# A change to a kernel

A Trainium2 kernel in raw Bass. Each change is traced through the code before it is run; then its result is given, and at the end why.

## The inputs

From the reference program:

~~~python
D_MODEL = 1024
BATCH = 1
SEQ = 256
DEPTH = 1
CONV_CH = D_MODEL // 2
CONV_K = 31
CONV_GROUPS = 8
POOL_CH = D_MODEL // 2
POOL_WINDOWS = (2, 4, 8, 16)
N_POOL_GROUPS = len(POOL_WINDOWS)
POOL_GROUP_CH = POOL_CH // N_POOL_GROUPS
POOL_GROUP_OUT = D_MODEL // N_POOL_GROUPS
N_BRANCH = 2
COL_A_VAL = CONV_CH
COL_A_GATE = 2 * CONV_CH
COL_POOL = 2 * CONV_CH + POOL_CH
COL_GATE_A = COL_POOL + D_MODEL
IN_COLS = COL_POOL + N_BRANCH * D_MODEL
D_FF = ((8 * D_MODEL // 3 + 127) // 128) * 128
FFN_K = 3
ALPHA = (2.0 * DEPTH) ** 0.25
BETA = (8.0 * DEPTH) ** -0.25
LN_EPS = 1e-5
N_MOD = 6
DEPTH_2 = 2
N_MIXERS = 3
GDN_DK = 128
GDN_DV = 128
GDN_HEADS = D_MODEL // GDN_DK
GDN_CONV = 4
GDN_CHUNK = 64
GDN_QK = GDN_HEADS * GDN_DK
GDN_V = GDN_HEADS * GDN_DV
GDN_IN = 2 * GDN_QK + 2 * GDN_V + 2 * GDN_HEADS
MOBA_DH = 128
MOBA_HEADS = D_MODEL // MOBA_DH
MOBA_BLOCK = 256
MOBA_TOPK = 3
MOBA_QBLOCK = 16
ROPE_THETA = 500000.0
ROPE_DIMS = MOBA_DH // 4
RET_DK = 256
def setup_inputs(seed=0):
    out = dict(first_inputs(seed))
    for name, value in second_inputs(seed + 1).items():
        if name != "x":
            out[name + "_2"] = value
    return out
def setup_inputs(seed=0):
    import zlib
    import numpy as np
    out = dict(_drawn_inputs(seed))
    spreads = {}
    factors = {'b_ada': 8.0,
     'b_dw_a': 8.0,
     'ln_a_g': 8.0,
     'ln_a_b': 49.013,
     'pool_scale': 8.0,
     'b_dw_f': 8.0,
     'a_norm_g_2': 22.712}
    for name, (base, spread) in spreads.items():
        noise = np.random.default_rng([zlib.crc32(name.encode()), seed]).standard_normal(out[name].shape)
        drawn = base * np.exp(spread * noise) if base else spread * noise
        out[name] = jnp.asarray(drawn.astype(out[name].dtype))
    for name, factor in factors.items():
        out[name] = (out[name] * factor).astype(out[name].dtype)
    return out
~~~

## The kernel

This version passes the check below. Parts that the changes do not touch are left out, as marked.

~~~python
from contextlib import ExitStack
import numpy as np
import concourse.bass as bass
from concourse import mybir
F = mybir.dt.float32
FR = mybir.dt.float32r
ALU = mybir.AluOpType
ACT = mybir.ActivationFunctionType
AX = mybir.AxisListType
P = 128
S = 256
D = 1024
NC = D // P
FF = 22
# ... lines 15 to 19 left out
RAW = 11
SPLIT = 5
# ... lines 22 to 41 left out
DELTA_TILES = [*range(8, 24), *range(8)]
# ... lines 43 to 80 left out
    plan, rows = [], [("ada", n) for n in range(16, 48)]
# ... lines 82 to 89 left out
PLAN = stream_plan()
PLAIN = [("up", 0), ("up", FF), ("up", 1)]
UNITS = [u for u in PLAN if u[0] != "ada" and u not in PLAIN]
UNIT = {u: j for j, u in enumerate(UNITS)}
# ... lines 94 to 99 stand in the diff
OUT_BANKS = {"x1": (1, 2, 3, 4), "h2": (4, 5, 2, 3), "x2": (2, 3, 0, 7)}
UP_BANKS = (6, 7, 0, 1)
DOWN_BANK = 2
class Ring:
    def __init__(self, first):
        self.n, self.out = 2, dict(first)
    def take(self, out_by):
        b = 4 + self.n % 4
        self.n += 1
        was, self.out[b] = self.out.get(b), out_by
        return b, was
def delta_order(do):
# ... lines 112 to 120 left out
    def tile(n, *between):
        for half in (0, 1):
            do["tile"](n, half)
            if len(between) > half and between[half]:
                for what in between[half]:
# ... lines 126 to 134 stand in the diff
            do["gsum"]()
        elif n == 6:
# ... lines 137 to 151 left out
    for k in range(2, 8):
# ... lines 153 to 158 left out
        elif k == 6:
            do["klen"]()
# ... lines 161 to 171 stand in the diff
    tile(14, [step], [step, then("solve", 0)])
    tile(15, [step, then("state", 0)], [step])
    tile(16, [step, then("carry", 0)], [step])
    tile(17, [step, then("vturn", 1), then("vturn", 3)], [then("solve", 2)])
    tile(18, [then("solve", 1)])
# ... lines 177 to 184 stand in the diff
    do["qk"](3)
    do["gsq"](2)
# ... lines 187 to 199 left out
SHARED = {"first_norm": ("xbn", "xmv", "xrs", "xstat", "xn_v", "xT_v"), "first_act": ("silu_c", "xsd", "xn_a", "xT_a"),
# ... lines 201 to 203 left out
          "rule_pe": ("kturn_mm", "kk", "P_mm", "T_mm", "TT_mm", "rv_mm", "vn_mm", "state_mm",
                      "carry_mm", "qss_mm", "qk", "o_mm", "gturn_mm"),
# ... lines 206 to 212 stand in the diff
class Marks:
# ... lines 214 to 220 left out
    def up(self, name, key=0):
        chain = SEM_OF.get(name, name)
        n = self.count[chain] = self.count.get(chain, 0) + 1
        if self.counting:
            assert (name, key) not in self.place, (name, key)
            self.place[name, key] = n
        assert self.place[name, key] == n, (name, key)
        return self.sem(name), 1
    def at(self, name, key=0):
        return self.sem(name), 1 if self.counting else self.place[name, key]
# ... lines 231 to 235 left out
    def wait_ge(self, sem, value):
        if self.passed.get(sem.name, 0) < value:
            self.passed[sem.name] = value
            self.g.wait_ge(sem, value)
class Counting:
    def wait_ge(self, sem, value):
        return self
    def then_inc(self, sem, value):
        return self
    def matmul(self, *a, **k):
        return self
    transpose = activation = tensor_tensor = tensor_scalar = scalar_tensor_tensor = tensor_copy = matmul
    tensor_reduce = reciprocal = stream_shuffle = tensor_tensor_reduce = memset = dma_start = bn_stats = bn_aggr = matmul
def program(nc, wts, head, vecs, csts, rows, xtok, xT, low_dram, inv_dram, out):
    with ExitStack() as ctx:
# ... lines 251 to 257 left out
        raw = sb("raw", [P, RAW, 1024])
        hi = sb("hi", [P, SPLIT, 1024], FR)
        lo = sb("lo", [P, SPLIT, 1024], FR)
        mod = sb("mod", [P, 48])
        ones = sb("ones", [P, 3, P])
        gap0 = sb("gap0", [P, 24])
        hh = sb("hh", [P, NC, S], FR)
        hl = sb("hl", [P, NC, S], FR)
# ... lines 266 to 269 left out
        crow = sb("crow", [P, D])
        xa = sb("xa", [P, NC, S])
        h = sb("h", [P, NC, S])
        B = [sb(f"B{i}", [P, NC, S]) for i in range(6)]
# ... lines 274 to 281 left out
        bank = [ctx.enter_context(nc.psum_tensor(f"ps{i}", [P, 512], F)) for i in range(8)]
        def V(name, i=0, n=1):
            return vec[:, VOFF[name] + i:VOFF[name] + i + n]
        def C(name, a=0, b=None):
            n = dict(CST)[name]
            return cst[:, COFF[name] + a:COFF[name] + (n if b is None else b)]
        ident, b_ada, c_col = first[:, 0:P], first[:, P:P + 48], first[:, P + 48:P + 56]
        marks = Marks(sem)
        up, at = marks.up, marks.at
        raws = [sem(f"s_raw{i}") for i in range(RAW)]
        s_vec, s_cst, s_x, s_out, s_first = sem("s_vec"), sem("s_cst"), sem("s_x"), sem("s_out"), sem("s_first")
        s_rows_in = sem("s_rows_in")
        s_xtok = [sem(f"s_xtok{c}") for c in range(2)]
        vec_in, cst_in, x_in, first_in = (s_vec, 16), (s_cst, 16), (s_x, 16), (s_first, 16)
# ... lines 296 to 322 left out
        yh, yl = hh[:, 4:8, :], hl[:, 4:8, :]
        qb, kb, vb = B[2], B[3], B[4]
# ... lines 325 to 330 stand in the diff
        beta, gg, gcol, nbeg, klen, ex, ax, rl, egc, kdec = (smv(o) for o in (0, 16, 32, 48, 64, 96, 112, 128, 144, 160))
# ... lines 332 to 339 left out
        kss, ks, qss, mo, ocf = (smv(o) for o in (176, 192, 208, 224, 240))
# ... lines 341 to 350 left out
            return bank[OUT_BANKS[nid][k // 2]][:, (k % 2) * S:(k % 2) * S + S]
# ... lines 352 to 358 stand in the diff
        ss = Z[:, 3072:4096].rearrange("p (g i s) -> p g i s", g=2, i=4)
# ... lines 360 to 366 left out
        ofin = h[:, :, :].rearrange("p a b -> p (a b)").rearrange("p (c n) -> p c n", c=2)
        nt = B[0][:, :, :].rearrange("p a b -> p (a b)").rearrange("p (c n) -> p c n", c=2)
        half_ev = ev[:, :, :].rearrange("p a b -> p (a b)").rearrange("p (c n) -> p c n", c=2)
        row_gb = B[2][:, :, :].rearrange("p a b -> p (a b)").rearrange("p (r n) -> p r n", r=2)
        fst, fmv, frs, fnm = (sm[:, a:b].rearrange("p (c n) -> p c n", c=2) for a, b in ((0, 24), (24, 28), (28, 30), (30, 32)))
# ... lines 372 to 380 left out
        xt = B[4][:, :, :].rearrange("p a b -> p (a b)").rearrange("p (c n) -> p c n", c=2)
        xh = B[5]
        yt = B[2][:, :, :].rearrange("p a b -> p (a b)").rearrange("p (c n) -> p c n", c=2)
        xst, xmv, xrs, xnm = sm[:, 0:24].rearrange("p (c n) -> p c n", c=2), sm[:, 24:28], sm[:, 28:30], sm[:, 30:31]
# ... lines 385 to 388 left out
        def sync(g, s):
# ... lines 390 to 392 left out
            for i in range(len(PLAN)):
# ... lines 394 to 399 left out
                if i >= RAW:
                    kind, n = PLAN[i - RAW]
                    if kind == "ada":
                        s.wait_ge(*at("ada", n))
# ... lines 404 to 410 stand in the diff
                    g.dma_start(B[2][:, :, :].rearrange("p a b -> p (a b)"), rows).then_inc(s_rows_in, 16)
                for what, q in DELTA_AT.get(PLAN[i][1], ()) if PLAN[i][0] == "gdn" else ():
# ... lines 413 to 426 left out
                    else:
                        s.wait_ge(s_inv, 16)
# ... lines 429 to 435 stand in the diff
        def gpsimd(g, s):
            g.memset(idle[:, :].bitcast(F), 1.0).then_inc(*up("fill", "idle"))
# ... lines 438 to 452 left out
            g.tensor_tensor(w_half, v[:, :, 0:64], v[:, :, 64:128], ALU.add).then_inc(*up("w_norm", "half"))
            s.wait_ge(*at("w_norm", "half"))
# ... lines 455 to 460 stand in the diff
                for _ in range(n):
                    g.matmul(bank[b][:, 0:S], idle[:, 0:P], idle[:, :], start=True, stop=True, skip_group_check=True)
# ... lines 463 to 467 left out
            def tile(kind, n, b, h_of, free=None, between=None):
                j = UNIT[kind, n]
# ... lines 470 to 476 stand in the diff
                        s.wait_ge(*at("hl", (h_of, part_of(k), 1)))
# ... lines 478 to 484 left out
            def first_tiles(units, banks, h_of, frees=()):
                for f in frees:
                    s.wait_ge(*f)
                for k in range(8):
                    s.wait_ge(*at("hl", (h_of, k)))
# ... lines 490 to 496 stand in the diff
                            m.then_inc(*up("unit", j))
            def rows_in(kind, k, b0, xh, xl, made, first, last, frees=()):
                j = UNIT[kind, k]
# ... lines 500 to 506 stand in the diff
                              last)
                    if last and n in (1, 3, 5):
                        m.then_inc(*up("acc", (kind, n // 2)))
                m.then_inc(*up("unit", j))
            spin(16)
            s.wait_ge(*first_in)
            for k in range(8):
                m = g.matmul(bank[k // 4][:, (k % 4) * P:(k % 4) * P + P], c_col[:, k:k + 1].to_broadcast([P, P]), ident,
                             start=k % 4 == 0, stop=True, skip_group_check=True)
                if k % 4 == 3:
                    m.then_inc(*up("c_mm", k // 4))
            spin(24)
            for c in range(2):
                s.wait_ge(*at("xn_v" if c else "xn_a"))
                for k in range(8):
# ... lines 522 to 551 left out
            for n in range(8):
# ... lines 553 to 559 stand in the diff
# ... lines 560 to 600 left out
            def turn_out(nid, between=None):
                for half in range(2):
                    for c in range(2):
                        s.wait_ge(*at("norm_a" if half else "norm_v", (nid, c)))
                        for k in range(4 * half, 4 * half + 4):
                            if k > 5 and nid == "h2":
                                s.wait_ge(*at("norm_a", (nid, 1)))
                            m = g.transpose(turned_out(nid, k)[:, c * P:c * P + P], nt[:, c, k * P:k * P + P], ident)
                        if between and not half and not c:
                            between()
                    m.then_inc(*up("turned", (nid, half)))
# ... lines 612 to 654 left out
            def carry_in(y, k, cs=(0, 1)):
                for c in cs:
# ... lines 657 to 660 left out
                    g.matmul(bank[2 * c + k // 4][:, (k % 4) * P:(k % 4) * P + P], xa[:, k, c * P:c * P + P], ident,
                             is_transpose=True, start=k % 4 == 0, stop=False, skip_group_check=True)
# ... lines 663 to 669 stand in the diff
                    for n in range(2):
                        m = three(bank[2 * c + n][:, :], wh[:, n * 512:n * 512 + 512], wl[:, n * 512:n * 512 + 512],
# ... lines 672 to 677 stand in the diff
                    m.then_inc(*up("unit", j))
# ... lines 679 to 686 left out
            def tokens_unit(kind, nid, k, c):
# ... lines 688 to 694 stand in the diff
                              hh[:, k, v], hl[:, k, v], k == 0, k == 7, flip=True)
# ... lines 696 to 736 left out
            def ffn(kup, kdown, h_of):
# ... lines 738 to 756 left out
# ... lines 757 to 777 stand in the diff
# ... lines 778 to 787 left out
# ... lines 788 to 794 stand in the diff
                        s.wait_ge(*(at("capped", (0, n)) if c else at("conv4", 7)))
# ... lines 796 to 799 left out
                m.then_inc(*up("unit", j))
# ... lines 801 to 807 stand in the diff
# ... lines 808 to 813 left out
                m.then_inc(*up("rows", (c, q)))
# ... lines 815 to 828 stand in the diff
# ... lines 829 to 879 left out
            def qk(u):
                b = take_bank("attn", u)
                s.wait_ge(*at("qsilu", 2 * u + 1))
                for n in range(4):
                    hd, sl = 2 * u + n % 2, slice(n // 2 * P, n // 2 * P + P)
                    m = g.matmul(bank[b][:, n * P:n * P + P], kb[:, hd, sl], qb[:, hd, sl], start=n == 0, stop=True,
                                 skip_group_check=True)
                m.then_inc(*up("qk", u))
# ... lines 888 to 933 left out
# ... lines 934 to 940 stand in the diff
# ... lines 941 to 1021 left out
        def scalar(g, s):
# ... lines 1023 to 1029 left out
            def table(f):
                s.wait_ge(*at("fill", "one"))
                g.activation(dummy[:, n_table[0]:n_table[0] + 1], ones[:, 2, 0:1], f)
                n_table[0] += 1
# ... lines 1034 to 1037 left out
            for i in range(2):
                s.wait_ge(*at("c_mm", i))
                g.activation(crow[:, i * 512:i * 512 + 512], bank[i][:, :], ACT.Silu).then_inc(*up("silu_c", i))
            table(ACT.Sqrt)
            s.wait_ge(*at("fill", "eps2"))
            for c in range(2):
                s.wait_ge(*at("xmv", c))
                g.activation(xrs[:, c:c + 1], xmv[:, 2 * c + 1:2 * c + 2], ACT.Sqrt, bias=eps[:, 0:1]).then_inc(*up("xsd", c))
            s.wait_ge(*at("xstat"))
            g.activation(xt[:, 0, :], xt[:, 0, :], ACT.Identity, scale=xrs[:, 0:1], bias=xnm).then_inc(*up("xn_a"))
            for b in (0, 2):
                s.wait_ge(*at("xT_mm", b))
                g.activation(xh[:, 2 * b:2 * b + 2, :].rearrange("p a b -> p (a b)"), bank[4 + b][:, :],
                             ACT.Copy).then_inc(*up("xT_a", b))
            high(0)
            for k in range(8):
                s.wait_ge(*at("mod", ("sh1", k)))
                s.wait_ge(*(at("xT_v", k // 2) if k // 2 % 2 else at("xT_a", k // 2)))
                g.activation(hh[:, k, :], xh[:, k, :], ACT.Identity, scale=modcol("sc1")(k),
                             bias=modcol("sh1")(k)).then_inc(*up("hh", ("h1", k)))
                g.activation(h[:, k, :], xh[:, k, :], ACT.Identity, scale=modcol("sc1")(k),
                             bias=modcol("sh1")(k)).then_inc(*up("h_f", k))
                if k == 0:
                    high(1)
                high(2 * k + 2)
                high(2 * k + 3)
            def diagonals(n):
# ... lines 1065 to 1236 left out
                def deviation(c):
                    s.wait_ge(*at("tmv", (nid, c)))
                    g.activation(frs[:, c, :], fmv[:, c, 1:2], ACT.Sqrt, bias=eps[:, 2:3]).then_inc(*up("tsd", (nid, c)))
# ... lines 1240 to 1297 left out
            ffn("up", "down", True)
# ... lines 1299 to 1305 stand in the diff
                return core_bank.take(None)[0]
            def zparts(k):
                high(UNIT["gz", k] + AHEAD)
            def zsilu():
                for b in (2, 0, 1, 3):
                    s.wait_ge(*(at("z_mm", b) if b != 3 else at("unit", UNIT["gz", 7])))
                    g.activation(zt[:, b // 2, b % 2 * 512:b % 2 * 512 + 512], bank[b][:, :],
# ... lines 1313 to 1318 stand in the diff
                    g.activation(beta, pba[:, :, 0:8], ACT.Exp, scale=-1.0).then_inc(*up("softe", "beta"))
# ... lines 1320 to 1341 left out
                g.activation(kdec[:, 0, :], kdec[:, 0, :], ACT.Exp).then_inc(*up("kdec"))
# ... lines 1343 to 1348 stand in the diff
                g.activation(dst, dst, ACT.Silu).then_inc(*up(("ksilu", "vsilu", "qsilu")[n // 8], n % 8))
            def gdn_tile(n, half):
                t = DELTA_TILES[n]
# ... lines 1352 to 1358 stand in the diff
                             scale=V("a_conv", t * 4 + 3)).then_inc(*up("conv4_0", n))
# ... lines 1360 to 1365 stand in the diff
                    table(ACT.Exp)
# ... lines 1367 to 1412 left out
            def qk(u):
                take_bank()
                s.wait_ge(*at("qsilu", 2 * u + 1))
                if u > 1:
                    s.wait_ge(*at("qss_mm", u - 2))
                g.activation(qsq[:, u % 2], qb[:, 2 * u:2 * u + 2, :], ACT.Square).then_inc(*up("qsq", u))
# ... lines 1419 to 1422 left out
# ... lines 1423 to 1434 stand in the diff
# ... lines 1435 to 1446 left out
# ... lines 1447 to 1453 stand in the diff
# ... lines 1454 to 1524 left out
        def vector(g, s):
# ... lines 1526 to 1540 left out
            def low(j):
                if j < len(UNITS):
                    s.wait_ge(*at("hi", j))
                    g.tensor_tensor(lo[:, j % SPLIT, :], raw[:, PLACE[j] % RAW, :], hi[:, j % SPLIT, :].bitcast(F),
                                    ALU.subtract).then_inc(*up("lo", j))
                    for i in range(PLACE[j] + 1, PLACE[j + 1] if j + 1 < len(UNITS) else len(PLAN)):
                        if PLAN[i][0] == "ada" and j > 15 and i - PLACE[j] <= LATE.get(j, 9):
                            ada(i)
            def residual_gated(nid, b0, kind, gate, name, n_xs):
                s.wait_ge(*at("mod", name))
                for n in range(8):
                    s.wait_ge(*at("xs", (n_xs, n)))
                    s.wait_ge(*(at("unit", UNIT[kind]) if n > 5 else at("acc", (kind[0], n // 2))))
                    g.scalar_tensor_tensor(out=xa[:, n, :], in0=acc(b0, n), scalar=gate(n), in1=xs[:, n, :], op0=ALU.mult,
                                           op1=ALU.add).then_inc(*up("res", (nid, n)))
            for c in range(2):
                s.wait_ge(*xtok_in[c])
                for i in range(2):
                    g.bn_stats(xst[:, c, 6 * i:6 * i + 6], xt[:, c, 512 * i:512 * i + 512]).then_inc(*up("xbn", (c, i)))
                s.wait_ge(*at("xbn", (c, 1)))
                g.bn_aggr(xmv[:, 2 * c:2 * c + 2], xst[:, c, :].rearrange("p (i n) -> p i n", i=2)).then_inc(*up("xmv", c))
            s.wait_ge(*first_in)
            ada(0)
            for c in range(2):
                s.wait_ge(*at("xsd", c))
                g.reciprocal(xrs[:, c:c + 1], xrs[:, c:c + 1]).then_inc(*up("xrs", c))
                s.wait_ge(*at("xrs", c))
                if c == 0:
                    g.scalar_tensor_tensor(out=xnm, in0=xmv[:, 0:1], scalar=-1.0, in1=xrs[:, 0:1], op0=ALU.mult,
                                           op1=ALU.mult).then_inc(*up("xstat"))
                else:
                    g.tensor_scalar(xt[:, 1, :], xt[:, 1, :], xmv[:, 2:3], xrs[:, 1:2], ALU.subtract,
                                    ALU.mult).then_inc(*up("xn_v"))
            ada(1)
            for b in (1, 3):
                s.wait_ge(*at("xT_mm", b))
                g.tensor_copy(xh[:, 2 * b:2 * b + 2, :].rearrange("p a b -> p (a b)"),
                              bank[4 + b][:, :]).then_inc(*up("xT_v", b))
            for k in range(8):
                if k:
                    ada(4 * k)
                    ada(4 * k + 1)
                low(2 * k)
                s.wait_ge(*at("h_f", k))
                s.wait_ge(*at("hh", ("h1", k)))
                g.tensor_tensor(hl[:, k, :], h[:, k, :], hh[:, k, :].bitcast(F), ALU.subtract).then_inc(*up("hl", ("h1", k)))
                low(2 * k + 1)
            low(16)
            low(17)
            s.wait_ge(*at("fill", "pad"))
# ... lines 1591 to 1729 left out
                    g.tensor_tensor(hl[:, k, :], o[:, k, :], hh[:, k, :].bitcast(F), ALU.subtract).then_inc(*up("hl", (nid, k)))
# ... lines 1731 to 1873 left out
            def ba():
# ... lines 1875 to 1886 left out
                g.tensor_scalar(rl, ax, 0.0, None, ALU.max).then_inc(*up("soft", 1))
                s.wait_ge(*at("soft", 1))
                g.scalar_tensor_tensor(out=ex, in0=rl, scalar=-2.0, in1=ax, op0=ALU.mult, op1=ALU.add).then_inc(*up("soft", 2))
# ... lines 1890 to 1895 stand in the diff
                s.wait_ge(*at("soft", 3))
                g.scalar_tensor_tensor(out=gg, in0=ex, scalar=-1.0, in1=sm[:, 80:88].unsqueeze(1).to_broadcast([P, 2, 8]),
                                       op0=ALU.mult, op1=ALU.mult).then_inc(*up("gg"))
                g.tensor_scalar(beta, beta, 1.0, None, ALU.add).then_inc(*up("soft", 4))
                s.wait_ge(*at("soft", 4))
# ... lines 1901 to 1907 stand in the diff
# ... lines 1908 to 1917 left out
            def scales():
# ... lines 1919 to 1921 left out
                s.wait_ge(*at("ks", 2))
# ... lines 1923 to 1937 stand in the diff
                low(UNIT["gdn", DELTA_TILES[23]] + AHEAD)
            def convolve(n):
                t = DELTA_TILES[n]
                dst, b = (kb, vb, qb)[n // 8][:, n % 8, :], tile_bank(n)
                s.wait_ge(*at("conv4_0", n))
                for i in (2, 1, 0):
                    d = 3 - i
                    m = g.scalar_tensor_tensor(out=dst[:, d:], in0=bank[b][:, 0:S - d], scalar=V("a_conv", t * 4 + i),
                                               in1=dst[:, d:], op0=ALU.mult, op1=ALU.add)
                    m.then_inc(*(up("conv4", n) if i == 0 else up("conv4_t", (n, i))))
                    if i:
                        s.wait_ge(*at("conv4_t", (n, i)))
# ... lines 1950 to 1957 left out
                    g.tensor_scalar(ks, kss, NORM_EPS, None, ALU.add).then_inc(*up("ks", 0))
# ... lines 1959 to 1962 left out
                    g.tensor_tensor(ks, ks, beta, ALU.mult).then_inc(*up("ks", 2))
# ... lines 1964 to 2037 left out
            def qk(u):
                b, hs = take_bank(), slice(2 * u, 2 * u + 2)
                s.wait_ge(*at("qk", u))
                g.tensor_tensor(two(aT, u), by_two(b), gr[:, :, hs, :], ALU.mult).then_inc(*up("attn", u))
                v = qdec[:, hs, :]
                s.wait_ge(*at("rows_out", (1, u // 2)))
                s.wait_ge(*at("qsilu", 2 * u + 1))
                g.tensor_tensor(v, v, qb[:, hs, P:2 * P], ALU.mult).then_inc(*up("qdec", u))
# ... lines 2046 to 2081 left out
            def gout(k):
                if k < 6:
# ... lines 2084 to 2093 stand in the diff
            norm_tokens("x4", ("w20", FF - 1), veccol("ln2_g_2", 0), veccol("ln2_b_2", 0), UNIT["vt", 2])
# ... lines 2095 to 2162 left out
            norm_tokens("x5", ("bout", 7), veccol("ln1_g_2", 1), veccol("ln1_b_2", 1), UNIT["w13r1", 2])
# ... lines 2164 to 2171 stand in the diff
                s.wait_ge(*at("fmv", c))
# ... lines 2173 to 2178 left out
                g.scalar_tensor_tensor(out=fnm[:, c, :], in0=fmv[:, c, 0:1], scalar=-1.0, in1=frs[:, c, :], op0=ALU.mult,
# ... lines 2180 to 2190 stand in the diff
        block = ctx.enter_context(nc.Block())
# ... lines 2192 to 2209 left out
    tri = (i[:, None] <= i[None, :]).astype(np.float32)
# ... lines 2211 to 2252 left out
    ada = g["w_ada"][0].T.reshape(48, P, D)
# ... lines 2254 to 2270 left out
def kernel(**inputs):
# ... lines 2272 to 2287 left out
    between = [nc.dram_tensor(f"between{i}", (2, 8, 8, 16, 16), F, kind="Internal").ap() for i in range(2)]
# ... lines 2289 to 2291 left out
~~~

## The check

Each version is built for the chip and then run in the instruction-level simulator with its race detector on. The run must end, and the outputs must be finite and agree with the reference within bounds. A version can fail by a data race, a semaphore race, a deadlock, NaN or inf, wrong values, a read of memory that it has not written, or a refusal by the build. The simulator fills memory that was never written with NaN and refuses most reads of bytes that still belong to an earlier tile. The race detector takes semaphore waits and drains, with what follows from them, as order. Queue order serves between TensorE's matmuls and transposes, except in the row-tile case below; on another engine it does not order a compute instruction's write after an earlier compute instruction's read, whatever the distance. It also counts as data races, when nothing orders them, two engines on one PSUM bank and 32-partition quadrant, reads included; two matmuls from different row tiles of one tiling mode into one bank and quadrant; and two Pool instructions in which different Q7 cores both read or both write the same 16 partitions, the cores being counted from each operand's start partition. A wait on an engine's compute instruction covers its earlier compute instructions. Most reads of SBUF or PSUM bytes last written under another tensor's name are refused, padding included.

## Change 1, to the kernel above

~~~diff
--- before.py
+++ after.py
@@ -94,6 +94,9 @@
 PLACE = [PLAN.index(u) for u in UNITS]
 ADA_OF = ["sc1", "sh1", "g1", "sc2", "sh2", "g2"]
 AHEAD = SPLIT - 1
+BY_POOL = [UNIT["gdn", t] + AHEAD for t in DELTA_TILES[:8]]
+def lo_of(j):
+    return "lo_pool" if j in BY_POOL else "lo", j
 BY_TOKENS = ("x3", "x4", "x5")
 LATE = {UNIT["pw", 3]: 0}
 TOK_BANKS = {"x1": (2, 3, 4, 5), "h2": (5, 2, 1, 3), "x2": (6, 0, 7, 1)}
@@ -126,9 +129,9 @@
                     what()
     def then(name, *a):
         return lambda: do[name](*a)
-    do["ba"]()
+    do["soft"](0)
     for n in range(8):
-        tile(n, [then("soft", 0)] if n == 0 else ())
+        tile(n)
         if n == 2:
             do["soft"](1)
         elif n == 5:
@@ -161,11 +164,9 @@
     do["zsilu"]()
     tile(8)
     tile(9)
-    do["fill"](0)
-    tile(10)
-    do["turnT"](0)
+    tile(10, [then("fill", 0), then("turnT", 0)])
     do["fill"](1)
-    tile(11, [step], [step])
+    tile(11, [step, then("conv", 10)], [step])
     tile(12, [step], [step])
     do["turnT"](1)
     tile(13, [step], [step, then("vturn", 0), then("vturn", 2)])
@@ -177,8 +178,8 @@
     tile(19, [then("qk", 0)], [then("state", 1), then("qsum", 0)])
     tile(20, [then("carry", 1)], [then("qk", 1)])
     tile(21, [then("solve", 3)], [then("o", 0), then("qsum", 1)])
-    tile(22, [then("o", 1), then("gsq", 0)], [then("gsq", 1), then("gate", 0, 1)])
-    tile(23, [then("qk", 2), then("qsum", 2)], [then("conv"), then("gturn", 0), then("gturn", 1)])
+    tile(22, [then("o", 1), then("gsq", 0), then("gsq", 1)], [then("conv", 22), then("gate", 0, 1)])
+    tile(23, [then("qk", 2)], [then("conv", 23), then("qsum", 2), then("attn", 2), then("gturn", 0), then("gturn", 1)])
     do["last"]()
     do["o"](2)
     do["gout"](0)
@@ -206,7 +207,7 @@
           "rule_act": ("ksq", "kd", "klen", "rv", "state", "qsq", "osq", "osd", "gh"),
           "rule_dve": ("kss", "ks", "low", "inv", "turnT", "T", "TT", "P", "wd", "vn", "r1", "qss", "qdec", "attn", "oss", "orms", "ocf",
                        "gated", "gl"), "merge": ("gated_a", "merged", "merged_lo"),
-          "last_norm": ("fbn", "fmv", "fcent", "frs", "fnm", "fgain", "out_tok"), "last_act": ("fsd", "fa"),
+          "last_norm": ("fbn", "fmv", "fcent", "frs", "fnm", "fgain", "out_tok"), "last_pool": ("pgain", "out_pool"), "last_act": ("fsd", "fa"),
           "tok_norm": ("tbn", "tmv", "trs", "tnm", "norm_v"), "tok_act": ("tsd", "norm_a"), "f4_act": ("f4_gate", "f4_hi"),
           "f4_dve": ("f4", "f4_lo")}
 SEM_OF = {e: name for name, events in SHARED.items() for e in events}
@@ -325,6 +326,7 @@
         w_norm = crow[:, 0:256].rearrange("p (u k n) -> p u k n", u=2, k=8)
         w_half, w_sums = (crow[:, a:a + 2 * n].rearrange("p (u n) -> p u n", u=2) for a, n in ((256, 64), (512, 16)))
         w_quarter = crow[:, 384:448].rearrange("p (u n) -> p u n", u=2)
+        rows_ba = crow[0:16, 768:1024]
         raw_ba = Z[:, 5120:5184]
         pba = Z[:, 5184:5216].rearrange("p (c n) -> p c n", c=2)
         mean_ba = Z[:, 5216:5248].rearrange("p (c n) -> p c n", c=2)
@@ -352,7 +354,7 @@
         def tokens_by(v, c, q):
             return v[:, c, 4 * q:4 * q + 4].unsqueeze(2).to_broadcast([P, 4, P])
         def tile_bank(n):
-            return (4, 5, 6, 1, 4, 6, 5, 1)[n] if n < 8 else n % 3
+            return (4, 6, 1, 7, 5, 4, 6, 1)[n] if n < 8 else n % 3
         def by_two(b):
             return bank[b][:, :].rearrange("p (c i s) -> p c i s", c=2, i=2)
         zt = B[5][:, :, :].rearrange("p a b -> p (a b)").rearrange("p (c n) -> p c n", c=2)
@@ -404,7 +406,7 @@
                     elif (kind, n) in PLAIN:
                         s.wait_ge(*at("plain", PLAIN.index((kind, n))))
                     else:
-                        s.wait_ge(*at("lo", UNIT[kind, n]))
+                        s.wait_ge(*at(*lo_of(UNIT[kind, n])))
                 g.dma_start(raw[:, i % RAW, :], wts[i]).then_inc(raws[i % RAW], 16)
                 if PLAN[i] == ("w131", 8):
                     s.wait_ge(*at("scores", 7))
@@ -429,7 +431,7 @@
                         g.dma_start(tm_blk, inv_dram.rearrange("q n b i j -> (b i) (q n) j")).then_inc(s_tm, 16)
             for c in range(2):
                 for n in range(2):
-                    s.wait_ge(*at("out_tok", (c, n)))
+                    s.wait_ge(*(at("out_tok", (c, n)) if c or not n else at("out_pool")))
                     v = slice(512 * n, 512 * n + 512)
                     g.dma_start(out[c, :, v], ofin[:, c, v]).then_inc(s_out, 16)
             s.wait_ge(s_out, 64)
@@ -455,6 +457,16 @@
             g.tensor_tensor(w_quarter, w_half[:, :, 0:32], w_half[:, :, 32:64], ALU.add).then_inc(*up("w_norm", "quarter"))
             s.wait_ge(*at("w_norm", "quarter"))
             g.tensor_tensor(w_sums, w_quarter[:, :, 0:16], w_quarter[:, :, 16:32], ALU.add).then_inc(*up("w_norm", "sums"))
+            for j in BY_POOL:
+                s.wait_ge(*at("hi", j))
+                g.tensor_tensor(lo[:, j % SPLIT, :], raw[:, PLACE[j] % RAW, :], hi[:, j % SPLIT, :].bitcast(F),
+                                ALU.subtract).then_inc(*up("lo_pool", j))
+            v = ofin[:, 0, 512:1024]
+            s.wait_ge(s_rows_in, 16)
+            s.wait_ge(*at("fa", 0))
+            g.tensor_tensor(v, v, row_gb[:, 0, 512:1024], ALU.mult).then_inc(*up("pgain"))
+            s.wait_ge(*at("pgain"))
+            g.tensor_tensor(v, v, row_gb[:, 1, 512:1024], ALU.add).then_inc(*up("out_pool"))
         def tensor(g, s):
             def spin(n, b=7):
                 s.wait_ge(*at("fill", "pad"))
@@ -470,7 +482,7 @@
                 wh, wl = slot(j)
                 if free:
                     s.wait_ge(*free)
-                s.wait_ge(*at("lo", j))
+                s.wait_ge(*at(*lo_of(j)))
                 for k in range(8):
                     if h_of in BY_TOKENS:
                         s.wait_ge(*at("hl", (h_of, part_of(k), 0)))
@@ -490,7 +502,7 @@
                     for (kind, n), b in zip(units, banks):
                         j = UNIT[kind, n]
                         wh, wl = slot(j)
-                        s.wait_ge(*at("lo", j))
+                        s.wait_ge(*at(*lo_of(j)))
                         m = three(bank[b][:, 0:S], wh[:, k * P:k * P + P], wl[:, k * P:k * P + P], hh[:, k, :],
                                   hl[:, k, :], k == 0, k == 7)
                         if k == 7:
@@ -500,7 +512,7 @@
                 wh, wl = slot(j)
                 for f in frees:
                     s.wait_ge(*f)
-                s.wait_ge(*at("lo", j))
+                s.wait_ge(*at(*lo_of(j)))
                 s.wait_ge(*made)
                 for n in range(8):
                     m = three(acc(b0, n), wh[:, n * P:n * P + P], wl[:, n * P:n * P + P], xh, xl, first and n % 2 == 0,
@@ -553,7 +565,7 @@
                 if n == 2:
                     j = UNIT["pool", 0]
                     wh, wl = slot(j)
-                    s.wait_ge(*at("lo", j))
+                    s.wait_ge(*at(*lo_of(j)))
                     for i in range(8):
                         s.wait_ge(*(at("gate_a", (1, 3, 7)[i // 2]) if i < 6 else at("yb", 1)))
                         s.wait_ge(*at("pooled", i // 2))
@@ -663,7 +675,7 @@
             def rows_out_of(kind, k, xh, xl, made, cs, last, between=None):
                 j = UNIT[kind, k]
                 wh, wl = slot(j)
-                s.wait_ge(*at("lo", j))
+                s.wait_ge(*at(*lo_of(j)))
                 s.wait_ge(*made)
                 for c in cs:
                     v = slice(c * P, c * P + P)
@@ -672,6 +684,8 @@
                                   xh[:, v], xl[:, v], False, last, flip=True)
                         if between and n == 0:
                             between()
+                        if last and kind == "w21" and n == 0:
+                            m.then_inc(*up("last_mm", c))
                     if last:
                         m.then_inc(*(up("unit", j) if c else up("tok", kind)))
                 if 1 in cs and not last:
@@ -688,7 +702,7 @@
                 j = UNIT[kind, k]
                 wh, wl = slot(j)
                 v = slice(c * P, c * P + P)
-                s.wait_ge(*at("lo", j))
+                s.wait_ge(*at(*lo_of(j)))
                 s.wait_ge(*at("hl", (nid, part_of(k), c)))
                 for n in range(2):
                     m = three(bank[2 * c + n][:, :], wh[:, n * 512:n * 512 + 512], wl[:, n * 512:n * 512 + 512],
@@ -757,21 +771,21 @@
                 down(FF - 2)
                 down(FF - 1)
             ffn("up", "down", "h2")
-            def ba(c, *ks):
-                s.wait_ge(*at("w_norm", "sums"))
-                for k in ks:
-                    s.wait_ge(*at("res", ("x2", k)))
-                    m = g.matmul(bank[5][:, c * 16:c * 16 + 16], xa[:, k, c * P:c * P + P], w_norm[:, 0, k, :],
-                                 start=c == 0 and k == 0, stop=k == 7, skip_group_check=True)
-                if c and k == 7:
-                    m.then_inc(*up("ba"))
             turn_in("x2", lambda k: at("res", ("x2", k)))
-            ba(0, *range(8))
-            g.matmul(bank[5][:, 32:64], ones[:, 2, :], w_sums.rearrange("p u n -> p (u n)"), start=False, stop=True,
+            s.wait_ge(*at("w_norm", "sums"))
+            for k in range(8):
+                s.wait_ge(*at("res", ("x2", k)))
+                m = g.matmul(bank[5][0:16, 0:S], w_norm[:, 0, k, :], xa[:, k, :], start=k == 0, stop=k == 7, skip_group_check=True)
+            m.then_inc(*up("ba"))
+            turn_out("x2")
+            g.matmul(bank[5][:, S + 32:S + 64], ones[:, 2, :], w_sums.rearrange("p u n -> p (u n)"), start=False, stop=True,
                      skip_group_check=True)
-            ba(1, *range(5))
-            turn_out("x2", lambda: ba(1, 5, 6, 7))
-            core_bank = Ring({4: ("conv4", 4), 5: ("conv4", 6), 6: ("conv4", 5), 7: ("gcum", 0)})
+            s.wait_ge(*at("rows_ba"))
+            for c in range(2):
+                m = g.matmul(bank[5][:, S + c * 16:S + c * 16 + 16], rows_ba[:, c * P:c * P + P], ident[0:16, 0:16], is_transpose=True,
+                             start=False, stop=True, skip_group_check=True)
+            m.then_inc(*up("ba_tok"))
+            core_bank = Ring({4: ("conv4", 5), 5: ("conv4", 4), 6: ("conv4", 6), 7: ("conv4", 3)})
             def take_bank(*out_by):
                 b, was = core_bank.take(out_by)
                 s.wait_ge(*at(*was))
@@ -788,7 +802,7 @@
             def z(k):
                 j = UNIT["gz", k]
                 wh, wl = slot(j)
-                s.wait_ge(*at("lo", j))
+                s.wait_ge(*at(*lo_of(j)))
                 for b in (2, 0, 1, 3) if k else (0, 2, 3, 1):
                     c, n = b // 2, b % 2
                     if k == 0 and b:
@@ -801,7 +815,7 @@
             def gsum():
                 s.wait_ge(*at("gg"))
                 for c in range(2):
-                    m = g.matmul(bank[7][:, c * 8:c * 8 + 8], C("tri"), gg[:, c, :], start=c == 0, stop=True,
+                    m = g.matmul(bank[0][:, c * 8:c * 8 + 8], C("tri"), gg[:, c, :], start=c == 0, stop=True,
                                  skip_group_check=True)
                 m.then_inc(*up("gsum"))
             def rows(c, q):
@@ -815,14 +829,15 @@
             def gdn_tile(n, half):
                 if n < 3:
                     if (n, half) == (0, 0):
-                        s.wait_ge(*at("raw_ba"))
-                        first_tiles([("gdn", t) for t in DELTA_TILES[:3]], (4, 5, 6), "x2", [at("hl", ("x2", 0))])
+                        first_tiles([("gdn", t) for t in DELTA_TILES[:3]], [tile_bank(t) for t in range(3)], "x2",
+                                    [at("hl", ("x2", 0))])
                     return
                 j = UNIT["gdn", DELTA_TILES[n]]
                 wh, wl = slot(j)
-                s.wait_ge(*(at("norm_a", ("x2", 1)) if n == 3 else at("conv4", (0, 2, 1, 3)[n - 4]) if n < 8 else
-                            at("z", n % 3) if n < 11 else at("conv4", n - 3)))
-                s.wait_ge(*at("lo", j))
+                if n > 3:
+                    s.wait_ge(*(at("raw_ba") if n == 4 else at("conv4", n - 5) if n < 8 else at("z", n % 3) if n < 11 else
+                                at("conv4", n - 3)))
+                s.wait_ge(*at(*lo_of(j)))
                 for k in range(4 * half, 4 * half + 4):
                     m = three(bank[tile_bank(n)][:, 0:S], wh[:, k * P:k * P + P], wl[:, k * P:k * P + P], hh[:, k, :],
                               hl[:, k, :], k == 0, k == 7)
@@ -934,7 +949,7 @@
             delta_order({"z": z, "ba": nothing, "soft": nothing, "gsum": gsum, "rows": rows, "decays": nothing, "tile": gdn_tile,
                          "kturn": kturn, "kk": kk, "inv": nothing, "fill": nothing, "turnT": nothing, "level_p": level_p,
                          "level_t": level_t, "vturn": vturn, "solve": solve, "state": state, "carry": carry,
-                         "last": residual_in, "conv": nothing, "qk": qk, "o": o, "gsq": nothing, "gate": nothing, "gturn": gturn, "gout": gout,
+                         "last": residual_in, "conv": nothing, "attn": nothing, "qk": qk, "o": o, "gsq": nothing, "gate": nothing, "gturn": gturn, "gout": gout,
                          "qsum": qsum, "zparts": nothing, "blocks": nothing, "klen": nothing, "zsilu": nothing})
             x4_free = [[at("ff_out", ("w130", 2 * FF - 4 + 2 * c + half)) for half in range(2)] for c in range(2)]
             ffn_tokens("w130", "w20", "w13r0", "x3", [[at(*core_bank.out[4 + 2 * c + half]) for half in range(2)] for c in range(2)],
@@ -1299,7 +1314,7 @@
             table(ACT.Sqrt)
             normed("x2")
             s.wait_ge(*at("ba"))
-            g.activation(raw_ba, bank[5][:, 0:64], ACT.Copy).then_inc(*up("raw_ba"))
+            g.activation(rows_ba, bank[5][0:16, 0:S], ACT.Copy).then_inc(*up("rows_ba"))
             turned_high("x2", veccol("ln2_g"), veccol("ln2_b"), xa)
             core_bank = Ring({})
             def take_bank():
@@ -1313,6 +1328,8 @@
                                  ACT.Silu).then_inc(*up("z", b))
             def soft(i):
                 if i == 0:
+                    s.wait_ge(*at("ba_tok"))
+                    g.activation(raw_ba, bank[5][:, S:S + 64], ACT.Copy).then_inc(*up("raw_ba"))
                     table(ACT.Exp)
                     g.activation(sm[:, 80:88], V("a_log", 0, 8), ACT.Exp).then_inc(*up("softe", 1))
                     s.wait_ge(*at("pba", 1))
@@ -1343,6 +1360,7 @@
             def klen_of():
                 s.wait_ge(*at("kss", (1, 1)))
                 g.activation(klen, kss, ACT.Sqrt, bias=eps[:, 1:2]).then_inc(*up("klen"))
+                table(ACT.Silu)
             def silu(n):
                 dst = (kb, vb, qb)[n // 8][:, n % 8, :]
                 s.wait_ge(*at("conv4", n))
@@ -1352,7 +1370,7 @@
                 if half == 0:
                     high(UNIT["gdn", t] + AHEAD)
                     return
-                if n > 4 and n != 8:
+                if n > 4 and n not in (8, 23):
                     silu(n - 1)
                 s.wait_ge(*at("unit", UNIT["gdn", t]))
                 g.activation((kb, vb, qb)[n // 8][:, n % 8, :], bank[tile_bank(n)][:, 0:S], ACT.Copy,
@@ -1360,6 +1378,8 @@
                 if n == 4:
                     for i in range(4):
                         silu(i)
+                elif n == 23:
+                    silu(22)
             def kturn(q):
                 b = [take_bank(), take_bank()]
                 if q:
@@ -1423,12 +1443,14 @@
             def o(u):
                 o_bank[u] = take_bank()
             def gsq(u):
-                if u in (1, 2):
+                if u == 2:
                     table(ACT.Sqrt)
                 s.wait_ge(*at("o_mm", u))
                 g.activation(two(tm, u), by_two(o_bank[u]), ACT.Square).then_inc(*up("osq", u))
             def gate(*us):
                 v = mo[:, :, 2 * us[0]:2 * us[-1] + 2]
+                if us[0] == 0:
+                    table(ACT.Sqrt)
                 s.wait_ge(*at("orms", us[-1]))
                 g.activation(v, v, ACT.Sqrt, scale=ALPHA2 ** 2).then_inc(*up("osd", us[-1]))
             def gturn(u):
@@ -1447,7 +1469,7 @@
             delta_order({"z": nothing, "ba": nothing, "soft": soft, "gsum": nothing, "rows": rows, "decays": decays,
                          "tile": gdn_tile, "kturn": kturn, "kk": kk, "inv": nothing, "fill": fill, "turnT": nothing,
                          "level_p": level_p, "level_t": level_t, "vturn": vturn, "solve": one_bank, "state": state,
-                         "carry": one_bank, "last": lambda: silu(23), "conv": nothing, "qk": qk, "o": o, "gsq": gsq, "gate": gate,
+                         "carry": one_bank, "last": lambda: silu(23), "conv": nothing, "attn": nothing, "qk": qk, "o": o, "gsq": gsq, "gate": gate,
                          "gturn": gturn, "gout": gout, "qsum": qsum, "zparts": zparts, "blocks": blocks, "klen": klen_of,
                          "zsilu": zsilu})
             table(ACT.Sqrt)
@@ -1890,6 +1912,7 @@
             def soft(i):
                 if i == 0:
                     g.tensor_reduce(blk_of, ident.rearrange("p (b j) -> p b j", b=8), AX.X, ALU.add).then_inc(*up("block_of"))
+                    ba()
                     return
                 s.wait_ge(*at("softe", 2))
                 g.tensor_tensor(ex, ex, rl, ALU.add).then_inc(*up("soft", 3))
@@ -1901,7 +1924,7 @@
                 g.reciprocal(beta, beta).then_inc(*up("beta"))
             def decay_sums():
                 s.wait_ge(*at("gsum"))
-                g.tensor_copy(gcol, bank[7][:, 0:16].rearrange("p (c n) -> p c n", c=2)).then_inc(*up("gcum"))
+                g.tensor_copy(gcol, bank[0][:, 0:16].rearrange("p (c n) -> p c n", c=2)).then_inc(*up("gcum"))
             def rows(c, q):
                 b = take_bank() if c else 2 + q
                 s.wait_ge(*at("rows", (c, q)))
@@ -1923,15 +1946,19 @@
                 g.tensor_tensor(kdec[:, 1, :], kdec[:, 0, :], ks[:, 0, :], ALU.mult).then_inc(*up("sdec"))
             def gdn_tile(n, half):
                 t = DELTA_TILES[n]
-                if n > 11:
-                    if half == 0 and n > 12:
+                if n > 10:
+                    if half == 0 and 11 < n < 23:
                         convolve(n - 1)
                     elif half and n < 23:
+                        low(UNIT["gdn", t] + AHEAD)
+                elif n == 10:
+                    if half == 0:
                         low(UNIT["gdn", t] + AHEAD)
                 elif half == 0:
                     if n == 5:
                         decay_sums()
-                    low(UNIT["gdn", t] + AHEAD)
+                    elif n > 7:
+                        low(UNIT["gdn", t] + AHEAD)
                 else:
                     convolve(n)
             def last():
@@ -2084,10 +2111,11 @@
                     low(UNIT["gout", k] + AHEAD)
             def nothing(*a):
                 pass
-            delta_order({"z": nothing, "ba": ba, "soft": soft, "gsum": nothing, "rows": rows, "decays": nothing,
+            delta_order({"z": nothing, "ba": nothing, "soft": soft, "gsum": nothing, "rows": rows, "decays": nothing,
                          "tile": gdn_tile, "kturn": kturn, "kk": kk, "inv": inv, "fill": nothing, "turnT": turnT,
                          "level_p": level_p, "level_t": level_t, "vturn": one_bank, "solve": solve, "state": one_bank,
-                         "carry": carry, "last": last, "conv": lambda: convolve(23), "qk": qk, "o": o, "gsq": gsq, "gate": gate, "gturn": gturn, "gout": gout,
+                         "carry": carry, "last": last, "conv": convolve, "qk": lambda u: qk(u) if u != 2 else None, "attn": qk,
+                         "o": o, "gsq": gsq, "gate": gate, "gturn": gturn, "gout": gout,
                          "qsum": qsum, "zparts": zparts, "blocks": scales, "klen": nothing, "zsilu": nothing})
             norm_tokens("x3", ("gout", 7), veccol("ln1_g_2", 0), veccol("ln1_b_2", 0), UNIT["w13r0", 2])
             ffn_tokens("w130", "w20", "w13r0")
@@ -2164,8 +2192,8 @@
             ffn_tokens("w131", "w21", "w13r1")
             s.wait_ge(s_rows_in, 16)
             for c in range(2):
-                s.wait_ge(*(at("unit", UNIT["w21", FF - 1]) if c else at("tok", "w21")))
                 for n in range(2):
+                    s.wait_ge(*(at("last_mm", c) if n == 0 else at("unit", UNIT["w21", FF - 1]) if c else at("tok", "w21")))
                     g.bn_stats(fst[:, c, 6 * n:6 * n + 6], bank[2 * c + n][:, :]).then_inc(*up("fbn", (c, n)))
                 s.wait_ge(*at("fbn", (c, 1)))
                 g.bn_aggr(fmv[:, c, :], fst[:, c, :].rearrange("p (i n) -> p i n", i=2)).then_inc(*up("fmv", c))
@@ -2180,11 +2208,11 @@
                                        op1=ALU.mult).then_inc(*up("fnm", c))
                 g.scalar_tensor_tensor(out=v, in0=v, scalar=frs[:, c, :], in1=row_gb[:, 1, 0:512], op0=ALU.mult,
                                        op1=ALU.add).then_inc(*up("out_tok", (c, 0)))
-                v = ofin[:, c, 512:1024]
-                s.wait_ge(*at("fa", c))
-                g.tensor_tensor(v, v, row_gb[:, 0, 512:1024], ALU.mult).then_inc(*up("fgain", c))
-                s.wait_ge(*at("fgain", c))
-                g.tensor_tensor(v, v, row_gb[:, 1, 512:1024], ALU.add).then_inc(*up("out_tok", (c, 1)))
+            v = ofin[:, 1, 512:1024]
+            s.wait_ge(*at("fa", 1))
+            g.tensor_tensor(v, v, row_gb[:, 0, 512:1024], ALU.mult).then_inc(*up("fgain", 1))
+            s.wait_ge(*at("fgain", 1))
+            g.tensor_tensor(v, v, row_gb[:, 1, 512:1024], ALU.add).then_inc(*up("out_tok", (1, 1)))
         for engine in (sync, gpsimd, scalar, tensor, vector):
             engine(Counting(), Counting())
         marks.ready()
~~~

### Trace

1. Hunks in order.
 - Tables: `BY_POOL` names eight units, and `lo_of` sends their semaphore key to `lo_pool`.
 - `delta_order`: `soft(0)` comes first, fill/turnT move into tile 10, and conv 10, 22, 23 and `attn` become explicit.
 - Semaphores: `last_pool` is added. Views: `rows_ba = crow[0:16, 768:1024]`.
 - `tile_bank`: first eight tiles on banks (4,6,1,7,5,4,6,1).
 - Sync: waits use `lo_of`, and one output piece waits on `out_pool`.
 - Pool: eight `lo` subtractions, plus gain and offset of `ofin[:,0,512:1024]`.
 - Tensor: `lo_of` waits, `last_mm`, the `ba` product in bank 5 as `[0:16, 0:S]`, sums and two transposes in bank 5 columns 256 to 319, a new Ring, gsum in bank 0, new frees for tiles 4, 5 and 7, none for tile 3.
 - Scalar: copies `rows_ba`, later `raw_ba`; table and silu order.
 - Vector: ba inside soft(0), gcol from bank 0, shifted low/convolve, statistics on `last_mm`, one half less at the end.

2. Pool `lo`. Can a unit be made twice or never? The printed tile order puts z after tile 7, so `UNIT["gdn", t] + 4` for t = 8..15 should be gdn 12..15 and gz 0..3; lines fixing the unit order are left out. For n below 8, Vector's `gdn_tile` at half 0 now does only `decay_sums` at n = 5, and `low` starts at n = 8, so exactly those eight calls vanish. Pool waits `at("hi", j)` and writes slot j % 5. The wait inside `high` that frees a slot is left out, but its output `hi` shares the slot index with `lo`. The printed consumers of gdn and gz tiles, and the sync refill of raw, ask `lo_of`. `low` also runs `ada` loads located between units; whether any stands after these units is in left-out plan lines.

3. Convolutions. Vector at n = 9: half 0 low, half 1 convolve(9). n = 10: low only, and `conv` 10 comes in tile 11 after its first half. n = 11: half 1 low. n = 12: half 0 convolve(11). n = 22: half 0 convolve(21), then `conv` 22 after half 1; 23 likewise. Each of 9..23 occurs once. Does Scalar wait for one too early? Its `tile(11, 1)` does silu(10), and Vector's convolve(10) precedes its own `tile(11, 1)`. At n = 23 Scalar issues conv4_0 for 23 before silu(22), while conv4 22 was already placed in tile 22. No cycle appears in these lines.

4. Banks of the first tiles. Tile 3 goes to bank 7 without its own free. Bank 7 held turned x2 columns 6 and 7; `first_tiles` waits `at("hl", (h_of, k))` for all eight k, made from those columns, and precedes tile 3 on the same engine. Tile 4 in bank 5 waits `raw_ba`; tiles 5, 6, 7 wait conv4 0, 1, 2, which are the tiles in banks 4, 6, 1. These match. gcol now comes from bank 0; Vector copies it at n = 5 half 0, before convolve(5), and Ring bank 4 waits conv4 5, so users behind that take follow it.

5. Bank 5, Tensor side. In order:
 - eight matmuls into `bank[5][0:16, 0:S]`, the last with `up("ba")`;
 - `turn_out("x2")`;
 - `g.matmul(bank[5][:, S + 32:S + 64], ones[:, 2, :], ...)`;
 - only then `s.wait_ge(*at("rows_ba"))`;
 - two transposes.
 Scalar side: `normed("x2")`, wait `ba`, then `g.activation(rows_ba, bank[5][0:16, 0:S], ACT.Copy)`.
 Is the sums matmul ordered against that copy? The copy reads bank 5, partitions 0 to 15, quadrant 0. The matmul writes partitions 0 to 127 of bank 5, quadrant 0 among them. The columns differ (0:256 against 288:320), but the Trainium skill's PSUM page says two engines on one bank and quadrant collide even on disjoint columns, reads included.

6. Could a wait inside `turn_out` supply the order? Its body is printed whole. It waits `norm_v` for half 0 and `norm_a` for half 1, both of x2; the h2 branch does not apply. `norm_v` belongs to Vector. `norm_a` is raised by Scalar in the norm work called as `normed("x2")`, which Scalar issues before the `rows_ba` copy. A wait on it covers earlier Scalar instructions, not the later copy. `turned` is only incremented. In the other direction, the copy waits only `ba`, which is raised before the sums matmul. Neither access therefore has to finish before the other starts. The first wait on `rows_ba` stands one instruction after the sums matmul. The transposes are ordered by it; the sums are not.

7. Is it the same in the version before? There the 0:64 columns of bank 5 were read once, after `ba`, which was raised in the `between` call of `turn_out` behind the sums matmul on the same engine. The split into two reads created the gap.

8. Written-bits of the same matmul. Bank 5 last held half of the down result: `DOWN_BANK = 2`, and `rows_in` fills eight accumulators, two per bank, starting only `first and n % 2 == 0`; with `n // 2` over 0..3 that gives banks 2 to 5. All columns and quadrants then carry set bits. The new start matmul has M = 16, so by the PSUM page it clears bits in quadrant 0 only. The sums matmul has `start=False`, so in partitions 32 to 127 it adds to old FFN sums. The same concerns the fp32 transposes, also `start=False`. So beta and decay would be wrong for most tokens: a second fault, visible only in values. The old c = 0 matmul wrote 128 partitions and cleared all quadrants.

9. Other new reads. `rows_ba` is written by Scalar before the transposes, under the wait, and ident[0:16, 0:16] matches K = 16. Pool's w_norm views shown end at column 544 of crow, below 768. The Pool tail waits `s_rows_in` and `fa` 0, then `pgain`; Sync waits `out_pool` for that piece. `last_mm` lets Vector read bank 2c while Tensor writes bank 2c + 1: different banks.

10. Ranking. The unordered pair on bank 5 quadrant 0 is present on every schedule, since no chain joins the sums matmul and the `rows_ba` copy. It is met as the x2 turn ends. The stale accumulation is equally certain but would show only when outputs are compared. The expected first failure is the bank conflict.

Verdict before the run: it fails with a data race (chance of passing: 4 in 100).

### Result

The version failed with a data race.

~~~text
PsumBankConflict: PSUM bank conflict (core 0): PE WRITE(ps5) and the earlier Activation READ(ps5) both use PSUM bank 5, partitions 0-31, and nothing orders them: the earlier instruction is Activation instruction #409 and engine PE is only synchronized with Activation instructions through #408.
Prior Instruction I-1683 : ACT Activation wait:S[s_ba]>=1 out=[dt.float32@crow_set+768:[[1024, 16], [1, 256]]] in=[dt.float32@ps5_set:[[512, 16], [1, 256]], 0, 1, 0] func=ActivationFunctionType.Copy  update:S[s_rows_ba]++1
Current Instruction I-6107 :  PE Matmult out=[dt.float32@ps5_set+288:[[512, 128], [1, 32]]] in=[dt.float32@crow_set+512:[[1024, 128], [1, 32]], dt.float32@ones_set+256:[[384, 128], [1, 128]]] start_tensor_calc=False stop_tensor_calc=True tile_size=(128, 128) tile_position=(0, 0) 
~~~

## Trying a fix

Steps 5 and 6 found it: I-6107 is the sums matmul (`ps5_set+288`), I-1683 the `rows_ba` copy, #409 against #408. The wait must precede that matmul. Step 8's stale bits in partitions 32 to 127 also need its `start=True`, safe once columns 0:256 are copied.

~~~diff
--- before.py
+++ after.py
@@ -779,7 +779,7 @@
             m.then_inc(*up("ba"))
             turn_out("x2")
-            g.matmul(bank[5][:, S + 32:S + 64], ones[:, 2, :], w_sums.rearrange("p u n -> p (u n)"), start=False, stop=True,
+            s.wait_ge(*at("rows_ba"))
+            g.matmul(bank[5][:, S + 32:S + 64], ones[:, 2, :], w_sums.rearrange("p u n -> p (u n)"), start=True, stop=True,
                      skip_group_check=True)
-            s.wait_ge(*at("rows_ba"))
             for c in range(2):
                 m = g.matmul(bank[5][:, S + c * 16:S + c * 16 + 16], rows_ba[:, c * P:c * P + P], ident[0:16, 0:16], is_transpose=True,
~~~

The copy needs only Scalar's `normed` work and `ba`, both free of the moved wait, so no cycle arises. `start=True` on 128 partitions clears all four quadrants; the two transposes then overwrite columns 256 to 287 without touching 288 to 319. No semaphore count changes. The remaining risk is a fault the first one hid: the reused last quarter of `crow`, bank 0 for `gsum`, or the Pool `lo` slots, whose guards are partly left out. Chance of passing: 77 in 100.

The patched version passed the check.

The run confirms that the patched version passes the check; it was not run on a chip. The moved wait cures the fault, giving up only that the sums matmul may run beside the copy. No run tested `start=True` alone. Both could also be had by issuing the sums matmul with `start=True` ahead of the eight `ba` matmuls, all of these then with `start=False`.

## Why change 1 failed

The deciding rule is in the message and in the Trainium skill's PSUM page: two engines on one bank and quadrant must be ordered, reads included, whatever the columns.

On a chip the pair is a hazard too. The skill gives `PSUM_COLLISION` and mostly wrong data for the reader if the two overlap; whether they overlap in this kernel is not run.

The trace in hindsight. The forecast was right, and steps 5 and 6 decided it. One detail is false: step 8 says that bank 5 held half of the down result, but eight accumulators at two per bank over banks 2 to 5 leave it a quarter; the argument does not depend on it. Step 8's second fault, the `start=False` sums over bits that M = 16 clears only in quadrant 0, was masked by the earlier stop; its wrong values are not run. It leans on the left-out body of `acc` for bank 5. The patched version does not have it, since its sums matmul has `start=True`. Step 2's unit order rests on left-out plan lines, and step 6 on the left-out place where `norm_a` is raised. The patched version keeps the Pool `lo` work, the shifted convolutions, the new banks and the `last_mm` statistics as the change made them, so its pass shows no fault behind the doubts of steps 2, 3, 4 and 9 that this check would catch.

To carry over. When one PSUM read is split in two with matmuls still to come into the same bank, check that each of those matmuls either is ordered before the first read, as by standing ahead of the increment which that read waits on, or waits for that read, in the same quadrant even at other columns. When a group's `start=True` matmul shrinks from 128 output partitions to 16, check which quadrants still get their written bits cleared.
